# A change to a kernel

A Trainium2 kernel in Tile. Each change is traced through the code before it is run; then its result is given, and at the end why.

## The inputs

From the reference program:

~~~python
D_MODEL = 1024
BATCH = 1
SEQ = 2048
DEPTH = 1
N_META = 16
RWKV_HEADS = 8
RWKV_HEAD_DIM = 64
RWKV_DIM = RWKV_HEADS * RWKV_HEAD_DIM
DECAY_LORA = 64
AAA_LORA = 64
GATE_LORA = 128
RWKV_GN_EPS = RWKV_HEAD_DIM * 1e-5
ATTN_Q_HEADS = 8
ATTN_KV_HEADS = 2
ATTN_HEAD_DIM = 64
ATTN_GROUP = ATTN_Q_HEADS // ATTN_KV_HEADS
ATTN_DIM = ATTN_Q_HEADS * ATTN_HEAD_DIM
KV_DIM = ATTN_KV_HEADS * ATTN_HEAD_DIM
WINDOW = 128
BLOCK = 128
REL_BUCKETS = 32
REL_MAX_EXACT = 16
REL_MAX_DIST = 128
D_FF = 2816
CONV_WIDTH = 3
NORM_EPS = 1e-6
MASK_VALUE = -1e30
RWKV_IN = 3 * RWKV_DIM + DECAY_LORA + AAA_LORA + GATE_LORA
ATTN_IN = ATTN_DIM + 2 * KV_DIM
IN_DIM = RWKV_IN + ATTN_IN
MIX_DIM = RWKV_DIM + ATTN_DIM
kernel_name = "hymba_rwkv7_swa_convffn_layer"
_first_inputs = setup_inputs
_narrow_inputs = setup_inputs
~~~

The reference program's inputs, by name, type and shape:

~~~text
x: float32 [1, 2048, 1024]
meta_tokens: float32 [16, 1024]
rel_bias: float32 [32, 8]
norm1_w: float32 [1, 1024]
w_in: float32 [1, 1024, 2560]
shift_mu: float32 [1, 1792]
decay_w0: float32 [1, 512]
decay_up: float32 [1, 64, 512]
aaa_a0: float32 [1, 512]
aaa_up: float32 [1, 64, 512]
gate_up: float32 [1, 128, 512]
k_k: float32 [1, 512]
k_a: float32 [1, 512]
r_k: float32 [1, 8, 64]
lnx_w: float32 [1, 512]
lnx_b: float32 [1, 512]
q_norm_w: float32 [1, 64]
k_norm_w: float32 [1, 64]
sinks: float32 [1, 8]
w_out: float32 [1, 1024, 1024]
norm2_w: float32 [1, 1024]
w_up: float32 [1, 1024, 5632]
conv_w: float32 [1, 3, 5632]
conv_b: float32 [1, 5632]
w_down: float32 [1, 2816, 1024]
~~~

## The kernel

This version passes the check below. Parts that the changes do not touch are left out, as marked.

~~~python
import math
from contextlib import ExitStack
import numpy as np
import concourse.bass as bass
import concourse.tile as tile
from concourse import mybir
F32 = mybir.dt.float32
F32R = mybir.dt.float32r
I32 = mybir.dt.int32
AF = mybir.ActivationFunctionType
ALU = mybir.AluOpType
AX = mybir.AxisListType
PSUM = bass.MemoryType.PSUM
DRAM = bass.MemoryType.DRAM
D = 1024
SEQ = 2048
META = 16
FF = 2816
NFT = FF // 128
PAD = 48
TCKW = dict(schedule_with_timeline_sim=True)
NEG = -1e30
HDEC = 0.5 * math.exp(-0.5)
GROUPS = ([[(0, 64, 0), (64, 128, 1)]] + [[(0, 128, b), (128, 128, b + 1)] for b in range(2, 16, 2)]
          + [[(0, 128, 16)]])
ORDER = "B F0 P0 F1 P1 c1 K I0 F2 A00 P2 F3 P3 A01 A1 I1 j C0 N".split()
LAST = "B F0 P0 F1 P1 c1 F2 P2 I0 F3 K P3 I1 A0 C0 j C1 J".split()
FIRST = "B F0 P0 F1 P1 I0 K F2 A00 P2 F3 P3 A01 A1 c1 I1 j C0".split()
PARTS = [384, 384, 256]
HMAX = max(PARTS)
UB, TWB, RAWB, OPB, GHB, TB, CB, DB = 2, 5, 3, 4, 3, 2, 1, 2
WBUF, QKB = 5, 2
DOWN = 400
GN = 256
C_MU, C_W0, C_A0, C_KK, C_KA, C_RK, C_LNW, C_LNB = 0, 14, 18, 22, 26, 30, 34, 38
C_QN, C_KN, C_CW0, C_CW1, C_CW2, C_CB, C_SINK = 42, 43, 44, 88, 132, 176, 220
C_N1, C_N2 = 228, 236
N_COLS = 244
D_OMU, D_HW0, D_HA0, D_NKK, D_HKA, D_OKA, D_QN8 = 0, 14, 18, 22, 26, 30, 34
N_DCOLS = 35
def bc(ap, n, axis):
    shape = list(ap.shape)
    shape.insert(axis, n)
    return ap.unsqueeze(axis).to_broadcast(shape)
class Pools:
    def __init__(self, default, **pools):
        self.default, self.by_tag = default, {}
        for pool, tags in pools.values():
            self.by_tag.update((t, pool) for t in tags.split())
    def tile(self, shape, dtype, tag, **kw):
        return self.by_tag.get(tag, self.default).tile(shape, dtype, tag=tag, **kw)
class Queue:
    def __init__(self, tc):
        self.tc, self.nc, self.last = tc, tc.nc, None
    def _pin(self, ins):
        if self.last is not None:
            self.tc.add_manual_dep(
                ins.ins, self.last, mybir.DependencyInfo(mybir.DependencyClass.NoSync, mybir.DependencyReason.DATA),
                reason="queue order")
        self.last = ins.ins.name
    def matmul(self, *args, **kw):
        self._pin(self.nc.tensor.matmul(*args, **kw))
    def transpose(self, *args, **kw):
        self._pin(self.nc.tensor.transpose(*args, **kw))
class K:
    def __init__(self, tc, a, out, dbg):
        self.tc, self.nc, self.a, self.out, self.dbg = tc, tc.nc, a, out, dbg
        self.qa, self.qb, self.qc, self.qp, self.qf = [Queue(tc) for _ in range(5)]
    def rsqrt(self, pool, y, v, tag):
        nc = self.nc
        p, n = v.shape
        t = pool.tile([128, n], F32, tag=tag, name=tag, bufs=2)[0:p]
        yi, vi = y.bitcast(I32), v.bitcast(I32)
        nc.vector.tensor_scalar(yi, vi, 1, None, op0=ALU.arith_shift_right)
        nc.vector.tensor_scalar(yi, yi, -1.0, float(0x5F3759DF), op0=ALU.mult, op1=ALU.add)
        for _ in range(3):
            nc.vector.tensor_tensor(t, y, y, op=ALU.mult)
            nc.vector.scalar_tensor_tensor(t, t, -0.5, v, op0=ALU.mult, op1=ALU.mult)
            nc.vector.scalar_tensor_tensor(y, t, 1.5, y, op0=ALU.add, op1=ALU.mult)
    def norm_block(self, pool, xt, rows):
        nc = self.nc
        junk = pool.tile([128, D // 2], mybir.dt.bfloat16, tag="junk", name="junk", bufs=1)
        s2 = pool.tile([128, 2], F32, tag="ss", name="ss", bufs=2)[0:rows]
        ss, rs = s2[:, 0:1], pool.tile([128, 1], F32, tag="rs", name="rs", bufs=2)[0:rows]
        for h in range(2):
            nc.scalar.activation(junk[0:rows], xt[:, h * 512:h * 512 + 512], AF.Square, scale=1.0 / 32.0,
                                 accum_out=s2[:, h:h + 1])
        nc.vector.scalar_tensor_tensor(ss, ss, 1e-6, s2[:, 1:2], op0=ALU.add, op1=ALU.add)
        self.rsqrt(pool, rs, ss, "nwx")
        nc.vector.tensor_scalar(xt, xt, rs, None, op0=ALU.mult)
    def transpose_block(self, ptag, u, rows, nw, hi, lo, col):
        nc = self.nc
        for h in range(2):
            ps = self.psum.tile([128, 512], F32, tag=ptag, name="tp", bufs=4 if ptag == "up" else 2)
# ... lines 95 to 112 left out
    def wsplit(self, pool, src, shape, tag, rb=2, wb=2):
        nc = self.nc
        raw = pool.tile(shape, F32, tag="wraw", name="wraw", bufs=rb)
        nc.sync.dma_start(raw, src)
        hi = pool.tile(shape, F32R, tag=tag + "h", name=tag + "h", bufs=wb)
        lo = pool.tile(shape, F32R, tag=tag + "l", name=tag + "l", bufs=wb)
        nc.scalar.activation(hi, raw, AF.Copy)
        nc.gpsimd.tensor_tensor(lo, raw, hi.bitcast(F32), op=ALU.subtract)
        return hi, lo
    def weight(self, key, src, shape):
        nc = self.nc
        t = self.wp.tile([128, 2, 512], F32R, tag="w", name="w", bufs=WBUF)
# ... lines 125 to 128 left out
        raw = self.wp.tile([128, *shape], F32, tag="w", name="wraw", bufs=WBUF)
# ... lines 130 to 132 left out
        self.kept[key] = self.kp.tile([128, 2, 512], F32, tag=f"k{len(self.kept)}", name="kept")
        nc.sync.dma_start(self.kept[key], t.bitcast(F32))
        return hi, lo
    def mm3(self, out, lh, ll, rh, rl, start, stop):
        mm = self.qa.matmul
        mm(out, lh, rh, start=start, stop=False)
        mm(out, lh, rl, start=False, stop=False)
        mm(out, ll, rh, start=False, stop=stop)
    def dump(self, name, ap):
        if self.dbg and name in self.dbg:
            self.nc.sync.dma_start(self.dbg[name], ap)
    def constants(self, cp):
        nc, a = self.nc, self.a
        self.ident = cp.tile([128, 128], F32, name="ident")
        nc.sync.dma_start(self.ident, a["cst"][:, 0:128])
        self.cols = cp.tile([128, N_COLS], F32, name="cols")
        nc.sync.dma_start(self.cols, a["cols"])
        self.sums = cp.tile([128, 2, 17], F32, name="sums")
        nc.gpsimd.memset(self.sums, 1.0)
    def constants1(self, cp):
        nc, a, cols = self.nc, self.a, self.cols
        cst = cp.tile([128, 256], F32, name="cst")
        nc.sync.dma_start(cst, a["cst"][:, 256:512])
        self.bones, self.msmask = cst[:, 0:128], cst[:, 128:256]
        self.bones2 = cp.tile([128, 2], F32, name="bones2")
        nc.vector.tensor_copy(self.bones2, self.bones.rearrange("p (h d) -> p h d", h=2)[:, :, 0])
        d = self.dcols = cp.tile([128, N_DCOLS], F32, name="dcols")
# ... lines 160 to 166 left out
        self.dup = cp.tile([128, 512], F32, name="dup")
        nc.sync.dma_start(self.dup, a["dup"])
        self.gup = cp.tile([128, 512], F32, name="gup")
        nc.sync.dma_start(self.gup, a["gup"])
        self.reset = cp.tile([128, 4, 64], mybir.dt.bfloat16, name="reset")
        nc.gpsimd.memset(self.reset, 1.0)
        nc.gpsimd.memset(self.reset[:, :, 0:1], 0.0)
        self.last = cp.tile([128, 14], F32, name="last")
        nc.gpsimd.memset(self.last, 0.0)
        ap = lambda shape, dtype, name: self.sp.tile(shape, dtype, tag=name, name=name)
        self.kt = [ap([128, 272], F32, f"kt{i}") for i in range(4)]
        self.vb = [ap([128, 128], F32, f"vb{i}") for i in range(4)]
        self.metav = ap([64, 4, 128], F32, "metav")
        nc.gpsimd.memset(self.metav, 0.0)
        nc.gpsimd.memset(self.kt[1], 0.0)
        nc.gpsimd.memset(self.vb[0], 0.0)
        self.S = [self.wp.tile([128, 2, 64], F32, name=f"S{i}") for i in range(2)]
        for s in self.S:
            nc.gpsimd.memset(s, 0.0)
        self.bias = ap([128, 8, 272], F32, "bias")
        self.bias1, self.bias0 = [v.rearrange("p (h j) -> p h j", j=16) for v in (self.vb[3], self.vb[2][0:16])]
    def make_bias(self):
        nc, a, sp = self.nc, self.a, self.sp
        def scratch():
            return sp.tile([128, D], F32, tag="xt", name="xb", bufs=2)
        def bank():
            return self.psum.tile([128, 512], F32, tag="at", name="psb", bufs=2)
        anti = sp.tile([128, 4, 272], F32, tag="pr", name="anti", bufs=1)[:, 0, 0:128]
# ... lines 195 to 205 left out
        ed = self.dp.tile([8, 576], F32, name="ed")
        nc.sync.dma_start(ed, ext)
        def hankel(h0, hn, off, pn, n, pstep=1):
            ap = ed[h0:h0 + hn, off:off + n].unsqueeze(0).to_broadcast([pn, hn, n])
            l = [list(x) for x in ap.ap]
            l[0][0] = pstep
            return bass.AP(ap.tensor, ap.offset, l)
        def flip(dst, src, anti):
            ps = bank()
            n = src.shape[1]
            o = ps[0:dst.shape[0], 0:n]
            nc.tensor.matmul(o, anti, src, start=True, stop=True)
            nc.vector.tensor_copy(dst, o)
        for h0, hn in ((0, 3), (3, 3), (6, 2)):
            F = scratch()
# ... lines 221 to 227 left out
        F = scratch()
# ... lines 229 to 232 left out
    def phase1(self):
        tc, nc, a = self.tc, self.nc, self.a
        with ExitStack() as es:
            pool = lambda name, **kw: es.enter_context(tc.tile_pool(name=name, bufs=1, **kw))
            cp = pool("c1")
            self.sp = Pools(
                None,
                early=(pool("early"), "xh xl xt junk ss rs nwx sq th ta cs W Wi nkk r k v wa gd kb kss krn nwa rb"),
                att=(pool("att"), "kt0 kt1 kt2 kt3 vb0 vb1 vb2 vb3 metav bias "
                     "q qk qsq qs qr nwq pr pm ot pt0 pt1 pt2 m4 l4 e4 nt tt tm"),
                duo0=(pool("duo0"), "ar0 ms0 kbt0 vu0 TT0 gt0 gb0 wc0 tx0"),
                duo1=(pool("duo1"), "ar1 ms1 kbt1 vu1 TT1 gt1 gb1 wc1 tx1"))
            self.wp = self.sp.default = pool("late")
            self.psum = Pools(pool("psl", space=PSUM), early=(pool("pse", space=PSUM), "at fx"))
            self.dp = es.enter_context(tc.tile_pool(name="dp", bufs=2, space=DRAM))
            self.kp, self.kept = es.enter_context(tc.tile_pool(name="kp", bufs=1, space=DRAM)), {}
# ... lines 249 to 252 left out
    def begin(self, g):
        nc, sp = self.nc, self.sp
        blocks = GROUPS[g]
        n = sum(b[1] for b in blocks)
        xh = sp.tile([128, 8, GN], F32R, tag="xh", name="xh")
        xl = sp.tile([128, 8, GN], F32R, tag="xl", name="xl")
# ... lines 259 to 261 left out
        for off, rows, b in blocks:
            xt = sp.tile([128, D], F32, tag="xt", name="xt", bufs=2)
# ... lines 264 to 271 left out
    def outputs(self, tag, bufs):
        return [self.sp.tile([128, 4, GN], F32R, tag=tag + p, name=tag + p, bufs=bufs) for p in "hl"]
    def group(self, g, prev):
        ctx = dict(u=[None, None])
        self.final = ctx if g == len(GROUPS) - 1 else None
        for step in (LAST if g == len(GROUPS) - 1 else FIRST if g == 0 else ORDER):
            self.step(step, ctx, prev, g)
        return ctx
    def step(self, step, ctx, prev, g):
# ... lines 281 to 310 left out
        elif kind == "A":
            if i < len(ctx["blocks"]):
                self.attention_block(ctx["blocks"][i], ctx, [int(x) for x in step[2:]] or [0, 1])
        else:
            self.project(ctx)
    def duo(self, d):
        sp, nch = self.sp, self.nch
        return dict(
            gt=sp.tile([128, 2, GN], F32, tag=f"gt{d}", name="gt"),
            gb=sp.tile([128, 2, GN], F32, tag=f"gb{d}", name="gb"),
            wc=sp.tile([128, 2, 4], F32, tag=f"wc{d}", name="wc"),
            vu=sp.tile([128, 2, 4, 128], F32, tag=f"vu{d}", name="vu"),
            TT=sp.tile([128, 8, 64], F32, tag=f"TT{d}", name="TT"),
            tx=sp.tile([32, 8, 32], F32, tag=f"tx{d}", name="tx"),
            nd=self.dp.tile([2, 2, nch, 64, 64], F32, tag="nd", name="nd"),
            td=self.dp.tile([4 * nch, 2, 32, 32], F32, tag="td", name="td"),
            nch=nch, ar=[], ms=[], kbt=[])
    def gemm(self, t):
        nc, n = self.nc, self.n
        ps = self.psum.tile([128, 512], F32, tag="g", name="g", bufs=2)
        for kh in range(2):
            hi, lo = self.weight(("wt", t, kh), self.a["wt"][t, :, kh * 4:kh * 4 + 4], [4, 128])
            for kk in range(4):
                k = kh * 4 + kk
                self.mm3(ps[:, 0:GN], hi[:, kk, :], lo[:, kk, :], self.xh[:, k, :], self.xl[:, k, :], k == 0, k == 7)
        return ps[:, 0:n]
    def shifted(self, t, j, tag, bufs=1):
        nc, n = self.nc, self.n
        ps = self.gemm(t)
        o = self.sp.tile([128, GN], F32, tag=tag, name=tag, bufs=bufs)[:, 0:n]
        mu = self.cols[:, C_MU + j:C_MU + j + 1]
        nc.scalar.activation(o, ps, AF.Copy, scale=self.dcols[:, D_OMU + j:D_OMU + j + 1])
        nc.vector.scalar_tensor_tensor(o[:, 1:n], ps[:, 0:n - 1], mu, o[:, 1:n], op0=ALU.mult, op1=ALU.add)
        nc.vector.scalar_tensor_tensor(o[:, 0:1], self.last[:, j:j + 1], mu, o[:, 0:1], op0=ALU.mult, op1=ALU.add)
        nc.vector.tensor_copy(self.last[:, j:j + 1], ps[:, n - 1:n])
        return o
    def lora(self):
        nc = self.nc
        self.wa = self.shifted(0, 0, "wa", 1)
        nc.scalar.activation(self.wa[0:64], self.wa[0:64], AF.Tanh)
        self.gd = self.shifted(1, 1, "gd", 1)
        nc.scalar.activation(self.gd, self.gd, AF.Tanh, scale=0.5)
        nc.vector.tensor_scalar(self.gd, self.gd, 0.5, 0.5, op0=ALU.mult, op1=ALU.add)
    def block_sums(self, sq, ps, off):
        for b, (o, rows, _) in enumerate(self.blocks):
            self.qf.matmul(ps[0:rows, off + 2 * b:off + 2 * b + 2], sq[:, o:o + rows], self.bones2,
                                  start=True, stop=True)
    def spread(self, src, nb, idx):
        nc, sp, n = self.nc, self.sp, self.n
        ps = self.psum.tile([128, 512], F32, tag="fx", bufs=2, name="spr")
        for b, (o, rows, _) in enumerate(self.blocks):
            rb = sp.tile([128, 2, 64], F32, tag="rb", name="rb", bufs=2)
            nc.scalar.activation(rb[0:rows], bc(src[0:rows, idx(b):idx(b) + 2], 64, 2), AF.Copy)
            self.qf.transpose(ps[:, o:o + rows], rb.rearrange("p h d -> p (h d)")[0:rows],
                                self.ident[0:rows, 0:rows])
        return ps[:, 0:n]
    def features(self, i, u):
        nc, sp, n, nch = self.nc, self.sp, self.n, self.nch
        cols, dcols = self.cols, self.dcols
        col = lambda c: cols[:, c + i:c + i + 1]
        dcol = lambda c: dcols[:, c + i:c + i + 1]
        V, A, P, T = nc.vector, nc.scalar, nc.gpsimd, self.qf
        def tmp(tag, bufs=1):
            return sp.tile([128, GN], F32, tag=tag, name=tag, bufs=bufs)[:, 0:n]
        def ch(ap):
            return ap.rearrange("p (c t) -> p c t", t=64)
        fs = slice(i * 128, i * 128 + 128)
        pz = self.psum.tile([128, 512], F32, tag="fx", bufs=2, name="pz")[:, 0:n]
        T.matmul(pz, self.dup[0:64, fs], self.wa[0:64], start=True, stop=True)
        th = tmp("th")
        A.activation(th, pz, AF.Tanh, bias=dcol(D_HW0), scale=0.5)
        pa = self.psum.tile([128, 512], F32, tag="fx", bufs=2, name="pa")[:, 0:n]
        T.matmul(pa, self.dup[64:128, fs], self.wa[64:128], start=True, stop=True)
        ta = tmp("ta")
        A.activation(ta, pa, AF.Tanh, bias=dcol(D_HA0), scale=0.5)
        pg = self.psum.tile([128, 512], F32, tag="fx", bufs=2, name="pg")[:, 0:n]
# ... lines 387 to 389 left out
        V.tensor_scalar(th, th, 1.0, None, op0=ALU.add)
        cs = th
        V.tensor_tensor_scan(cs, self.reset.rearrange("p c t -> p (c t)")[:, 0:n], th, 0.0, op0=ALU.mult, op1=ALU.add)
        W = sp.tile([128, 4, 65], F32, tag="W", name="W")[:, 0:nch]
# ... lines 394 to 396 left out
        A.activation(Wi, cs, AF.Exp, scale=HDEC)
# ... lines 398 to 402 left out
        sq = tmp("sq")
        A.activation(sq, k, AF.Square, scale=col(C_KK))
        nb = len(self.blocks)
        pss = self.psum.tile([128, 512], F32, tag="fx", bufs=2, name="pss")
        self.block_sums(sq, pss, 0)
        ss = sp.tile([128, 6], F32, tag="kss", name="kss", bufs=2)[:, 0:2 * nb]
        rn = sp.tile([128, 6], F32, tag="krn", name="krn", bufs=2)[:, 0:2 * nb]
# ... lines 410 to 413 left out
        V.scalar_tensor_tensor(nkk, k, dcol(D_NKK), pn, op0=ALU.mult, op1=ALU.mult)
        t2 = tmp("sq")
        A.activation(t2, ta, AF.Identity, bias=dcol(D_OKA), scale=dcol(D_HKA))
        V.tensor_scalar(ta, ta, 0.5, 0.5, op0=ALU.mult, op1=ALU.add)
        P.tensor_tensor(k, k, t2, op=ALU.mult)
        ar = sp.tile([128, 4, 128], F32, tag=f"ar{i // 2}", name="ar", bufs=2)[:, 0:nch]
        kb = sp.tile([128, 4, 128], F32, tag="kb", name="kb", bufs=1)[:, 0:nch]
# ... lines 421 to 425 left out
        V.scalar_tensor_tensor(r, r, col(C_RK), k, op0=ALU.mult, op1=ALU.mult)
        pb = self.psum.tile([128, 512], F32, tag="fx", bufs=2, name="pb")[:, 0:n]
        T.matmul(pb, self.bones, r, start=True, stop=True)
        gb = u["gb"][:, e, 0:n]
        V.tensor_tensor(gb, pb, v, op=ALU.mult)
        V.scalar_tensor_tensor(gb, gb, col(C_LNB), gt, op0=ALU.add, op1=ALU.mult)
        u["ar"].append(ar)
        u["kb"], u["v"] = kb, v
    def take_sums(self, dst, src, w, eps, scale, op):
        nc = self.nc
        if self.g == 0:
            nc.vector.memset(dst[64:128, 0:w], 1.0)
            nc.vector.tensor_scalar(dst[0:64, 0:w], src[0:64, 0:w], scale, eps, op0=ALU.mult, op1=op)
            nc.vector.tensor_scalar(dst[:, w:], src[:, w:], scale, eps, op0=ALU.mult, op1=op)
        else:
            nc.vector.tensor_scalar(dst, src, scale, eps, op0=ALU.mult, op1=op)
    def prep(self, i, u):
        nc, sp, nch = self.nc, self.sp, self.nch
        V, A, P, T = nc.vector, nc.scalar, nc.gpsimd, self.qp
        e = i % 2
        ar, kb, v = u["ar"][e], u["kb"], u["v"]
        ms = sp.tile([128, 2, 4, 128], F32, tag=f"ms{i // 2}", name="ms", bufs=2)[:, :, 0:nch]
        hss = [slice(0, 64), slice(64, 128)]
        def banks(name):
            return [self.psum.tile([128, 512], F32, tag="at", bufs=2, name=name) for _ in range(2)]
# ... lines 451 to 456 left out
        for hd, ps in enumerate(pss):
# ... lines 458 to 461 left out
        kbt = sp.tile([128, 4, 128], F32, tag=f"kbt{i // 2}", name="kbt", bufs=2)[:, 0:nch]
        ps = self.psum.tile([128, 512], F32, tag="at", bufs=2, name="vp")
        pv = ps.rearrange("p (c t) -> p c t", t=128)
# ... lines 465 to 468 left out
        ps = self.psum.tile([128, 512], F32, tag="at", bufs=2, name="kbtp")
        pv = ps.rearrange("p (c t) -> p c t", t=128)
# ... lines 471 to 473 left out
        for hd, hs in enumerate(hss):
# ... lines 475 to 477 left out
    def invert(self, d, u):
        nc, sp, nch = self.nc, self.sp, u["nch"]
        V, P = nc.vector, nc.gpsimd
        H = 4 * nch
        np_ = 8 * H
        nt = sp.tile([128, 32, 32], F32, tag="nt", name="nt")
        tt = sp.tile([128, 8, 32], F32, tag="tt", name="tt")
        tm = sp.tile([128, 80], F32, tag="tm", name="tm")
# ... lines 486 to 498 left out
        for b in range(2):
            for q in range(4):
                p0 = (b * 4 + q) * H
                nc.sync.dma_start(tdw[b, q], tt[p0:p0 + H])
        TT, G = u["TT"], 2 * nch
        tdr = u["td"].rearrange("x b m i -> b m x i")
        for hd in range(2):
            p0, xs = 64 * hd, slice(hd * G, hd * G + G)
            nc.sync.dma_start(TT[p0:p0 + 32, 0:G, 0:32], tdr[0][:, xs])
            nc.sync.dma_start(TT[p0 + 32:p0 + 64, 0:G, 32:64], tdr[1][:, xs])
            P.memset(TT[p0 + 32:p0 + 64, 0:G, 0:32], 0.0)
        nc.sync.dma_start(u["tx"][:, 0:G], tdr[1][:, G:2 * G])
    def chain(self, d, u, ctx):
        if ctx is self.final:
            with self.tc.high_priority(300):
                self.chain_(d, u, ctx)
        else:
            self.chain_(d, u, ctx)
    def chain_(self, d, u, ctx):
        nc, sp, n, nch = self.nc, self.sp, ctx["n"], ctx["nch"]
        V, A, P, T = nc.vector, nc.scalar, nc.gpsimd, self.qb
        S, TT, ar, wc, ms, kbt, vu = self.S[d], u["TT"], u["ar"], u["wc"], u["ms"], u["kbt"], u["vu"]
        G = 2 * nch
        units = [(e, hd, slice(hd * 64, hd * 64 + 64)) for e in range(2) for hd in range(2)]
        def ma_tile(name):
            return self.psum.tile([128, 512], F32, tag="ma", name=name, bufs=1)
        T1 = xx = sp.tile([128, 16, 32], F32, tag="yt", name="T1")
        rows = [(slice(64, 96), slice(32, 64), slice(0, 32)), (slice(0, 32), slice(0, 32), slice(32, 64))]
        ps = ma_tile("xp")
        for hd, (rt, rx, ro) in enumerate(rows):
            V.transpose(T1[rt, 8 * hd:8 * hd + G, :], TT[64 * hd:64 * hd + 32, 0:G, 0:32])
        for x in range(G):
            for hd, (rt, rx, ro) in enumerate(rows):
                T.matmul(ps[rx, x * 32:x * 32 + 32], ms[x // nch][rt, hd, x % nch, 32:64], T1[rt, 8 * hd + x, :],
                         start=True, stop=True)
        V.tensor_copy(xx[0:64, 0:G, :], ps[0:64, 0:G * 32].rearrange("p (j c) -> p j c", c=32))
        ps = ma_tile("tp2")
        for x in range(G):
            for hd, (rt, rx, ro) in enumerate(rows):
                T.matmul(ps[ro, x * 32:x * 32 + 32], xx[rx, x, :], u["tx"][:, x] if hd else TT[32:64, x, 32:64],
                         start=True, stop=True)
        pv = ps[:, 0:G * 32].rearrange("p (j c) -> p j c", c=32)
        V.tensor_copy(TT[0:32, 0:G, 32:64], pv[0:32])
        A.activation(TT[64:96, 0:G, 32:64], pv[32:64], AF.Copy)
        nb2 = (nch + 1) // 2
        yt = sp.tile([128, 2, 256], F32, tag="yt", name="yt")
        if nch % 2:
            P.memset(yt[64:128, nb2 - 1, :], 0.0)
        for c in range(nch):
            ma = ma_tile("ma")
            cb = self.psum.tile([128, 512], F32, tag="cb", name="cb", bufs=1)
# ... lines 550 to 553 left out
            z = sp.tile([128, 128], F32, tag="z", name="z", bufs=1)
# ... lines 555 to 567 left out
            sw = sp.tile([128, 2, 64], F32, tag="sw", name="sw", bufs=1)
# ... lines 569 to 577 left out
        mean = sp.tile([128, 8], F32, tag="gm", name="gm")[:, 0:nh]
        rstd = sp.tile([128, 8], F32, tag="gr", name="gr")[:, 0:nh]
        var = sp.tile([128, 8], F32, tag="gv", name="gv")[:, 0:nh]
        ysq = sp.tile([128, 2, 256], F32, tag="yy", name="ysq")[:, 0:nb2]
        V.tensor_reduce(mean, yv, axis=AX.X, op=ALU.add)
        V.tensor_scalar(mean, mean, 1.0 / 64.0, None, op0=ALU.mult)
        V.tensor_tensor(yv, yv, bc(mean, 64, 2), op=ALU.subtract)
# ... lines 585 to 588 left out
        V.tensor_tensor(yv, yv, bc(rstd, 64, 2), op=ALU.mult)
        ps = ma_tile("yp")
# ... lines 591 to 593 left out
        yy = sp.tile([128, 2, 256], F32, tag="yy", name="yy")[:, :, 0:n]
# ... lines 595 to 601 left out
    def attention_features(self):
        nc, sp = self.nc, self.sp
        V, A, P, T = nc.vector, nc.scalar, nc.gpsimd, self.qf
        bl = [(off, rows, b) if b else (PAD, META, 0) for off, rows, b in self.blocks]
        def gemm(name, src, n):
            pss = [self.psum.tile([128, 512], F32, tag="g", name="g", bufs=2) for _ in bl]
            m = src.shape[2]
            for t in range(8 // m):
                hi, lo = self.weight((name, t), src[t], [m, n])
                for kk in range(m):
                    k = t * m + kk
                    for (off, rows, b), ps in zip(bl, pss):
                        self.mm3(ps[0:rows, 0:n], self.xh[:, k, off:off + rows], self.xl[:, k, off:off + rows],
                                 hi[:, kk, :], lo[:, kk, :], k == 0, k == 7)
            return pss
        self.q = sp.tile([128, 4, GN], F32, tag="q", name="q")
        pq = gemm("q", self.a["wq"], 512)
        qks = []
        for (off, rows, b), ps in zip(bl, pq):
            qk = sp.tile([128, 640], F32, tag="qk", name="qk", bufs=QKB)[0:rows]
            A.activation(qk[:, 0:512], ps[0:rows], AF.Copy)
            qks.append(qk)
        pkv = gemm("kv", self.a["wkv"], 256)
        for (off, rows, b), ps, qk in zip(bl, pkv, qks):
            A.activation(qk[:, 512:640], ps[0:rows, 0:128], AF.Copy)
            V.tensor_copy(self.vb[b % 4] if b else self.metav[0:16, 0, :], ps[0:rows, 128:256])
            for h in range(1, 4) if b == 0 else ():
                nc.sync.dma_start(self.metav[16 * h:16 * h + 16, h, :], self.metav[0:16, 0, :])
            sq = sp.tile([128, 640], F32, tag="qsq", name="qsq")[0:rows]
            A.activation(sq, qk, AF.Square)
            ss = sp.tile([128, 10], F32, tag="qs", name="qs", bufs=2)[0:rows]
            rn = sp.tile([128, 10], F32, tag="qr", name="qr", bufs=2)[0:rows]
            V.tensor_reduce(ss, sq.rearrange("p (h d) -> p h d", d=64), axis=AX.X, op=ALU.add)
            V.tensor_scalar(ss, ss, 1.0 / 64.0, 1e-6, op0=ALU.mult, op1=ALU.add)
            self.rsqrt(sp, rn, ss, "nwq")
            qv = qk.rearrange("p (h d) -> p h d", d=64)
            P.tensor_tensor(qv, qv, bc(rn, 64, 2), op=ALU.mult)
            ps = self.psum.tile([128, 512], F32, tag="fx", bufs=2, name="qt")
            pv = ps.rearrange("p (i t) -> p i t", i=4)[:, :, 0:rows]
            for i in range(4):
                T.transpose(pv[:, i, :], qk[:, i * 128:i * 128 + 128], self.ident[0:rows, 0:rows])
            A.activation(self.q[:, :, off:off + rows], pv, AF.Copy, scale=self.dcols[:, D_QN8:D_QN8 + 1])
            ps = self.psum.tile([128, 512], F32, tag="fx", bufs=2, name="kt")
            T.transpose(ps[:, 0:rows], qk[:, 512:640], self.ident[0:rows, 0:rows])
            to = [(self.kt[b % 4], 144), (self.kt[(b + 1) % 4], 16)] if b else [(kt, 0) for kt in self.kt]
            for kt, c in to:
                A.activation(kt[:, c:c + rows], ps[:, 0:rows], AF.Copy, scale=self.cols[:, C_KN:C_KN + 1])
    def attention_block(self, blk, ctx, halves):
        nc, sp = self.nc, self.sp
        V, A, P, T = nc.vector, nc.scalar, nc.gpsimd, self.qc
        off, rows, b = blk
        kt, vb = self.kt[b % 4], self.vb[b % 4]
        nk = 272
        q0, nq = off, 128
        if b == 0:
            nk, q0, nq = 16, PAD, 16
        vprev = self.vb[(b - 1) % 4]
        if halves[0] == 0:
            self.ot = sp.tile([128, 4, 2, 64], F32, tag="ot", name="ot")[0:nq]
        for j in halves:
            js = slice(j * 64, j * 64 + 64)
            pr = sp.tile([128, 4, 272], F32, tag="pr", name="pr", bufs=1)
            m4 = sp.tile([128, 4], F32, tag="m4", name="m4", bufs=2)[0:nq]
            l4 = sp.tile([128, 4], F32, tag="l4", name="l4", bufs=2)[0:nq]
            e4 = sp.tile([128, 4], F32, tag="e4", name="e4", bufs=2)[0:nq]
            sink = self.cols[0:nq, C_SINK + 4 * j:C_SINK + 4 * j + 4]
            for h in range(4):
                hh = 4 * j + h
                ps = self.psum.tile([128, 512], F32, tag="at", name="ps", bufs=2)
                T.matmul(ps[0:nq, 0:nk], self.q[js, h, q0:q0 + nq], kt[js, 0:nk], start=True, stop=True)
                if b == 1:
                    V.tensor_tensor(pr[:, h, 0:16], ps[:, 0:16], self.bias1[:, hh, :], op=ALU.add)
                    P.memset(pr[:, h, 16:144], NEG)
                    V.tensor_tensor(pr[:, h, 144:272], ps[:, 144:272], self.bias[:, hh, 144:272], op=ALU.add)
                    V.tensor_reduce(m4[:, h:h + 1], pr[:, h, :], axis=AX.X, op=ALU.max)
                    V.tensor_tensor(m4[:, h:h + 1], m4[:, h:h + 1], sink[:, h:h + 1], op=ALU.max)
                else:
                    bt = self.bias0[:, hh, :] if b == 0 else self.bias[:, hh, :]
                    V.tensor_tensor_reduce(pr[0:nq, h, 0:nk], ps[0:nq, 0:nk], bt, 1.0, sink[:, h:h + 1],
                                           ALU.add, ALU.max, m4[:, h:h + 1])
            V.tensor_tensor(e4, sink, m4, op=ALU.subtract)
# ... lines 683 to 688 left out
            pt0 = sp.tile([64, 128], F32, tag="pt0", name="pt0")
            ps = self.psum.tile([128, 512], F32, tag="at", name="pt", bufs=2)
# ... lines 691 to 695 left out
            else:
                po0, pv = pt0, ps[0:64, 0:128]
                pm = sp.tile([128, 4, 16], F32, tag="pm", name="pm")
# ... lines 699 to 702 left out
            for c in range(2 if b else 0):
                ps = self.psum.tile([128, 512], F32, tag="at", name="pt", bufs=2)
                for h in range(4):
                    T.transpose(ps[:, h * 128:h * 128 + 128], pr[:, h, 16 + c * 128:144 + c * 128], self.ident)
                pt = sp.tile([128, 512], F32, tag="pt%d" % (c + 1), name="pt%d" % (c + 1))
# ... lines 708 to 712 left out
            ps = self.psum.tile([128, 512], F32, tag="at", name="po", bufs=2)
# ... lines 714 to 723 left out
        if halves[-1] == 1:
            ps = self.psum.tile([128, 512], F32, tag="at", name="pf", bufs=2)
# ... lines 726 to 731 left out
    def project(self, ctx):
        nc, sp = self.nc, self.sp
        V = nc.vector
        bl = [(off, rows, 2 + (b - 1) * 128) if b else (62, 2, 0) for off, rows, b in ctx["blocks"]]
        for halves in ([[0], [1]] if len(bl) == 2 else [[0, 1]]):
            pss = {h: [self.psum.tile([128, 512], F32, tag="g", name="o", bufs=2) for _ in bl] for h in halves}
# ... lines 738 to 745 left out
            for half in halves:
                hs = slice(half * 512, half * 512 + 512)
                for (off, rows, row), ps in zip(bl, pss[half]):
                    t = sp.tile([128, 512], F32, tag="xr", name="xr", bufs=2)
# ... lines 750 to 753 left out
                    junk = sp.tile([128, 512], mybir.dt.bfloat16, tag="jk2", name="jk2", bufs=1)
# ... lines 755 to 757 left out
    def begin2(self, i, r0, up, nw, ops):
        nc = self.nc
        V, A, P = nc.vector, nc.scalar, nc.gpsimd
# ... lines 761 to 763 left out
        ss = up.tile([128, 13], F32, tag="ss", name="ss", bufs=2)[:, 0:nr]
        rs = up.tile([128, 13], F32, tag="rs", name="rs", bufs=2)[:, 0:nr]
# ... lines 766 to 768 left out
        def load(m, row, rows):
            u = up.tile([128, D], F32, tag="u", name="u", bufs=UB)[0:rows]
# ... lines 771 to 774 left out
            for h in range(2):
                ps = self.psum.tile([128, 512], F32, tag="up", name="tp")
# ... lines 777 to 782 left out
        def combine(q, col, rows):
            a11, a12, a21, a22 = q
            def tmp():
                return up.tile([128, 4, 128], F32, tag="tw", name="tw", bufs=TWB)[:, :, 0:rows]
            def put(o, src, eng):
                hi, lo = [x[:, :, col:col + rows] for x in ops[o]]
                A.activation(hi, src, AF.Copy)
                eng.tensor_tensor(lo, src, hi.bitcast(F32), op=ALU.subtract)
# ... lines 791 to 815 left out
    def phase2(self):
        tc, nc, a = self.tc, self.nc, self.a
        V, A, P = nc.vector, nc.scalar, nc.gpsimd
        cols = self.cols
        self.qa, self.qf = Queue(tc), Queue(tc)
        with ExitStack() as es:
            pool = lambda name, bufs=1, **kw: es.enter_context(tc.tile_pool(name=name, bufs=bufs, reuse_waits="tile", **kw))
            up = pool("u2")
            self.psum = Pools(pool("dn2", 4, space=PSUM), up=(pool("up2", 4, space=PSUM), "up"))
            nw = up.tile([128, D], F32, name="nw")
            nc.sync.dma_start(nw, a["n2"].unsqueeze(0).to_broadcast([128, D]))
            self.halo = up.tile([128, 2, 2, 4, 2], F32, name="halo")
            self.tail = up.tile([128, NFT, 2, 2], F32, name="tail")
            self.kp, self.kept = es.enter_context(tc.tile_pool(name="kp2", bufs=1, space=DRAM)), {}
# ... lines 830 to 832 left out
            def operands(i):
                if i and PARTS[i] == PARTS[i - 1]:
                    return ops
                oes.close()
                op = oes.enter_context(tc.tile_pool(name="o2", bufs=1, reuse_waits="tile"))
                self.oplace = (op, OPB + 2) if PARTS[i] < HMAX else (wp, OPB)
                return [[op.tile([128, 4, PARTS[i] + 2], F32R, name=f"a{p}{o}") for p in "hl"] for o in range(7)]
# ... lines 840 to 843 left out
            for i, half in enumerate(PARTS):
                N = half if i else half + 2
                nb = half // 64
                acc = []
                for b in range(nb):
                    acc.append(ac.tile([128, D], F32, tag=f"acc{b}", name=f"acc{b}"))
                    nc.sync.dma_start(acc[b], self.h2[r0 + 2 + b * 128:r0 + 130 + b * 128])
                grp = []
                for f in range(NFT):
                    gh = lp.tile([128, 2 * HMAX], F32R, tag="gh", name="gh", bufs=GHB)
                    gl = lp.tile([128, 2 * HMAX], F32R, tag="gl", name="gl", bufs=GHB)
                    cs = self.up_products(f, N, up, wp, sp, ops)
                    for t in range(2):
                        ts = []
                        for z in range(2):
                            c = cs[2 * t + z]
                            o = sp.tile([128, HMAX], F32, tag=f"t{z}", name=f"t{z}", bufs=TB)[:, 0:half]
# ... lines 861 to 886 left out
    def down(self, grp, acc, r0, last):
        nc = self.nc
        for b, t in enumerate(acc):
            bs = slice(b * 128, b * 128 + 128)
            for h in range(2):
                hs = slice(h * 512, h * 512 + 512)
                ps = self.psum.tile([128, 512], F32, tag="dn", name="dn")
# ... lines 894 to 899 left out
    def up_products(self, f, N, up, wp, sp, ops):
        nc = self.nc
        V, A, P = nc.vector, nc.scalar, nc.gpsimd
# ... lines 903 to 905 left out
        for z in range(2):
            raw = wp.tile([128, 8, 128], F32, tag="wraw", name="wraw", bufs=RAWB)
# ... lines 908 to 914 left out
        def comb(x, y):
            if not first:
                return None
            t = up.tile([128, 4, 128], F32, tag="tw", name="tw", bufs=TWB)
            V.tensor_tensor(t, x, y, op=ALU.subtract)
            return t
        def product(o, w):
            pool, bufs = self.oplace
            t = pool.tile([128, 2, 4, 128], F32R, tag="o", name="o", bufs=bufs)
# ... lines 924 to 926 left out
            else:
                A.activation(hi, w, AF.Copy)
                P.tensor_tensor(lo, w, hi.bitcast(F32), op=ALU.subtract)
                if o in (2, 3, 4, 5):
                    d = self.kept[o, f] = self.kp.tile([128, 2, 4, 128], F32, tag=f"k{o}_{f}", name="kept2")
                    nc.sync.dma_start(d, t.bitcast(F32))
            ps = self.psum.tile([128, 512], F32, tag="up", name="up")[:, 0:N]
# ... lines 934 to 937 left out
        def tile_(tag):
            t = sp.tile([128, HMAX + 2], F32, tag=tag, name=tag, bufs=CB)
            return t, t[:, h0:h0 + N]
        def before(t, src):
            if h0:
                P.tensor_copy(t[:, 0:2], src)
# ... lines 944 to 946 left out
        tt = V.tensor_tensor
# ... lines 948 to 955 left out
        tt(c11, p2, u, op=add)
        p6 = product(4, t2)
        tt(u, p6, u, op=add)
# ... lines 959 to 961 left out
        tt(u4, p5, u, op=add)
# ... lines 963 to 965 left out
        tt(c22, p7, u4, op=add)
        tt(u, p7, u, op=add)
        p3 = product(6, b22)
        tt(u4, p3, u4, op=add)
        t4 = comb(t2, b21)
        p4 = product(2, t4)
        tt(u, u, p4, op=sub)
# ... lines 973 to 977 left out
    def run(self):
        tc = self.tc
        with tc.tile_pool(name="c0", bufs=1) as cp, tc.tile_pool(name="hd", bufs=1, space=DRAM) as hp:
            self.h2 = hp.tile([2050, D], F32, name="h2")
            self.constants(cp)
            self.phase1()
            self.dump("h2", self.h2)
            self.phase2()
def _bucket(d):
    d = np.maximum(d, 0)
    df = np.maximum(d, 16).astype(np.float32)
    large = 16 + (np.log(df / np.float32(16)) / np.float32(math.log(8.0)) * np.float32(16)).astype(np.int32)
    return np.where(d < 16, d, np.minimum(large, 31))
def _constants():
# ... lines 992 to 1019 left out
    for e in range(3):
        H = 4 * (e + 2)
# ... lines 1022 to 1038 left out
    def c(v):
        return v.reshape(-1, 128).T
    def gv(v):
        return v.reshape(2, NFT, 128).transpose(1, 0, 2).reshape(2 * NFT, 128).T
    mu = f["shift_mu"][0]
    cols = np.concatenate([
        c(mu[np.concatenate([np.arange(1536, 1792), np.arange(0, 1536)])]),
        c(f["decay_w0"][0]), c(f["aaa_a0"][0]), c(f["k_k"][0]), c(f["k_a"][0]), c(f["r_k"][0].reshape(-1)),
        c(f["lnx_w"][0]), c(f["lnx_b"][0]),
        np.concatenate([f["q_norm_w"][0]] * 2)[:, None], np.concatenate([f["k_norm_w"][0]] * 2)[:, None],
        gv(f["conv_w"][0][0]), gv(f["conv_w"][0][1]), gv(f["conv_w"][0][2]), gv(f["conv_b"][0]),
# ... lines 1050 to 1057 left out
def kernel(**inputs):
# ... lines 1059 to 1062 left out
    for name, arr in _prepare(inputs).items():
        arrays[f"in_{name}"] = arr
        aps[name] = nc.dram_tensor(f"in_{name}", arr.shape, mybir.dt.from_np(arr.dtype), kind="ExternalInput").ap()
    out = nc.dram_tensor("out_0", (SEQ, D), F32, kind="ExternalOutput").ap()
# ... lines 1067 to 1071 left out
~~~

## The check

Each version is built for the chip and then run in the instruction-level simulator with its race detector on. The run must end, and the outputs must be finite and agree with the reference within bounds. A version can fail by a data race, a semaphore race, a deadlock, NaN or inf, wrong values, a read of memory that it has not written, or a refusal by the build. The simulator fills memory that was never written with NaN and refuses most reads of bytes that still belong to an earlier tile. Tile gives a tile its slot at its first write; tiles of one tag take their slots in the order in which the code first writes them, while other ready work may be reordered; a deadlock over slots is found when the kernel is built.

## Change 1, to the kernel above

~~~diff
--- before.py
+++ after.py
@@ -29,7 +29,7 @@
 PARTS = [384, 384, 256]
 HMAX = max(PARTS)
 UB, TWB, RAWB, OPB, GHB, TB, CB, DB = 2, 5, 3, 4, 3, 2, 1, 2
-WBUF, QKB = 5, 2
+WBUF, QKB = 5, 1
 DOWN = 400
 GN = 256
 C_MU, C_W0, C_A0, C_KK, C_KA, C_RK, C_LNW, C_LNB = 0, 14, 18, 22, 26, 30, 34, 38
@@ -174,11 +174,15 @@
         self.last = cp.tile([128, 14], F32, name="last")
         nc.gpsimd.memset(self.last, 0.0)
         ap = lambda shape, dtype, name: self.sp.tile(shape, dtype, tag=name, name=name)
-        self.kt = [ap([128, 272], F32, f"kt{i}") for i in range(4)]
+        self.kt = [ap([128, 272], F32R, f"kt{i}") for i in range(4)]
+        self.kl = [ap([128, 272], F32R, f"kl{i}") for i in range(4)]
         self.vb = [ap([128, 128], F32, f"vb{i}") for i in range(4)]
         self.metav = ap([64, 4, 128], F32, "metav")
         nc.gpsimd.memset(self.metav, 0.0)
-        nc.gpsimd.memset(self.kt[1], 0.0)
+        zero = self.sp.tile([128, 4, 272], F32, tag="pr", name="zero", bufs=1)[:, 0]
+        nc.gpsimd.memset(zero, 0.0)
+        for t in (self.kt[1], self.kl[1]):
+            nc.scalar.activation(t, zero, AF.Copy)
         nc.gpsimd.memset(self.vb[0], 0.0)
         self.S = [self.wp.tile([128, 2, 64], F32, name=f"S{i}") for i in range(2)]
         for s in self.S:
@@ -238,8 +242,8 @@
             self.sp = Pools(
                 None,
                 early=(pool("early"), "xh xl xt junk ss rs nwx sq th ta cs W Wi nkk r k v wa gd kb kss krn nwa rb"),
-                att=(pool("att"), "kt0 kt1 kt2 kt3 vb0 vb1 vb2 vb3 metav bias "
-                     "q qk qsq qs qr nwq pr pm ot pt0 pt1 pt2 m4 l4 e4 nt tt tm"),
+                att=(pool("att"), "kt0 kt1 kt2 kt3 kl0 kl1 kl2 kl3 ql vb0 vb1 vb2 vb3 metav bias "
+                     "q qk qs qr nwq pr pm ot pt0 pt1 pt2 m4 l4 e4 nt tt tm"),
                 duo0=(pool("duo0"), "ar0 ms0 kbt0 vu0 TT0 gt0 gb0 wc0 tx0"),
                 duo1=(pool("duo1"), "ar1 ms1 kbt1 vu1 TT1 gt1 gb1 wc1 tx1"))
             self.wp = self.sp.default = pool("late")
@@ -614,7 +618,8 @@
                         self.mm3(ps[0:rows, 0:n], self.xh[:, k, off:off + rows], self.xl[:, k, off:off + rows],
                                  hi[:, kk, :], lo[:, kk, :], k == 0, k == 7)
             return pss
-        self.q = sp.tile([128, 4, GN], F32, tag="q", name="q")
+        self.q = sp.tile([128, 4, GN], F32R, tag="q", name="q")
+        self.ql = sp.tile([128, 4, GN], F32R, tag="ql", name="ql")
         pq = gemm("q", self.a["wq"], 512)
         qks = []
         for (off, rows, b), ps in zip(bl, pq):
@@ -627,7 +632,7 @@
             V.tensor_copy(self.vb[b % 4] if b else self.metav[0:16, 0, :], ps[0:rows, 128:256])
             for h in range(1, 4) if b == 0 else ():
                 nc.sync.dma_start(self.metav[16 * h:16 * h + 16, h, :], self.metav[0:16, 0, :])
-            sq = sp.tile([128, 640], F32, tag="qsq", name="qsq")[0:rows]
+            sq = sp.tile([128, 4, 272], F32, tag="pr", name="qsq", bufs=1).rearrange("p h j -> p (h j)")[0:rows, 0:640]
             A.activation(sq, qk, AF.Square)
             ss = sp.tile([128, 10], F32, tag="qs", name="qs", bufs=2)[0:rows]
             rn = sp.tile([128, 10], F32, tag="qr", name="qr", bufs=2)[0:rows]
@@ -640,17 +645,23 @@
             pv = ps.rearrange("p (i t) -> p i t", i=4)[:, :, 0:rows]
             for i in range(4):
                 T.transpose(pv[:, i, :], qk[:, i * 128:i * 128 + 128], self.ident[0:rows, 0:rows])
-            A.activation(self.q[:, :, off:off + rows], pv, AF.Copy, scale=self.dcols[:, D_QN8:D_QN8 + 1])
+            qn = self.dcols[:, D_QN8:D_QN8 + 1]
+            qh = self.q[:, :, off:off + rows]
+            A.activation(qh, pv, AF.Copy, scale=qn)
+            V.scalar_tensor_tensor(self.ql[:, :, off:off + rows], pv, qn, qh.bitcast(F32), op0=ALU.mult, op1=ALU.subtract)
             ps = self.psum.tile([128, 512], F32, tag="fx", bufs=2, name="kt")
             T.transpose(ps[:, 0:rows], qk[:, 512:640], self.ident[0:rows, 0:rows])
-            to = [(self.kt[b % 4], 144), (self.kt[(b + 1) % 4], 16)] if b else [(kt, 0) for kt in self.kt]
-            for kt, c in to:
-                A.activation(kt[:, c:c + rows], ps[:, 0:rows], AF.Copy, scale=self.cols[:, C_KN:C_KN + 1])
+            kn = self.cols[:, C_KN:C_KN + 1]
+            for x, c in [(b % 4, 144), ((b + 1) % 4, 16)] if b else [(x, 0) for x in range(4)]:
+                kh = self.kt[x][:, c:c + rows]
+                A.activation(kh, ps[:, 0:rows], AF.Copy, scale=kn)
+                V.scalar_tensor_tensor(self.kl[x][:, c:c + rows], ps[:, 0:rows], kn, kh.bitcast(F32), op0=ALU.mult,
+                                       op1=ALU.subtract)
     def attention_block(self, blk, ctx, halves):
         nc, sp = self.nc, self.sp
         V, A, P, T = nc.vector, nc.scalar, nc.gpsimd, self.qc
         off, rows, b = blk
-        kt, vb = self.kt[b % 4], self.vb[b % 4]
+        kt, kl, vb = self.kt[b % 4], self.kl[b % 4], self.vb[b % 4]
         nk = 272
         q0, nq = off, 128
         if b == 0:
@@ -668,7 +679,10 @@
             for h in range(4):
                 hh = 4 * j + h
                 ps = self.psum.tile([128, 512], F32, tag="at", name="ps", bufs=2)
-                T.matmul(ps[0:nq, 0:nk], self.q[js, h, q0:q0 + nq], kt[js, 0:nk], start=True, stop=True)
+                qh, ql = [q[js, h, q0:q0 + nq] for q in (self.q, self.ql)]
+                T.matmul(ps[0:nq, 0:nk], qh, kt[js, 0:nk], start=True, stop=False)
+                T.matmul(ps[0:nq, 0:nk], qh, kl[js, 0:nk], start=False, stop=False)
+                T.matmul(ps[0:nq, 0:nk], ql, kt[js, 0:nk], start=False, stop=True)
                 if b == 1:
                     V.tensor_tensor(pr[:, h, 0:16], ps[:, 0:16], self.bias1[:, hh, :], op=ALU.add)
                     P.memset(pr[:, h, 16:144], NEG)
~~~

### Trace

1. The hunks in order.
 - `WBUF, QKB = 5, 1`: tag `qk` drops from two slots to one.
 - `constants1`: `kt0..3` become F32R and new `kl0..3` [128,272] F32R appear. A `zero` tile on tag `pr` feeds ACT copies into `kt[1]` and `kl[1]`.
 - `phase1`: `kl0..3` and `ql` join pool `att`; `qsq` leaves.
 - `attention_features`, allocation: `q` becomes F32R and `ql` is new.
 - `attention_features`, squares: `sq` moves to tag `pr`, a view of [rows,640].
 - `attention_features`, writes: q is split into `q`/`ql` and k into `kt`/`kl`, each by an ACT copy and a V subtract.
 - `attention_block`: one F32 matmul becomes three F32R matmuls into the same `at` bank.

2. Zero tile: who writes it, and is its slot free? `nc.gpsimd.memset(zero, 0.0)` fills [128,272] of a [128,4,272] tile, and two ACT copies read exactly that part. The next `pr` tile is `anti` in `make_bias`, first written later in the code. The readers of `zero` need only the memset, so its slot is released. `kt[1]` and `kl[1]` are written over 0:272. Closed by `for t in (self.kt[1], self.kl[1])`.

3. Are all bytes of `kl` written before reads? With b=0, x runs 0..3 at c=0 and writes columns 0:16 of all four. With b=1, `kl[1]` gets 144:272 and `kl[2]` gets 16:144. Block 0 reads 0:16 of `kl[0]`. Block 1 reads 0:272 of `kl[1]`, whose 16:144 are zeros. With b=2, `kl[2]` gets 144:272 and is complete. With b=15, `kl[3]` gets 144:272 and `kl[0]` gets 16:144, ready for b=16, which adds 144:272. Coverage equals that of `kt`; the loop pairs `(b % 4, 144), ((b + 1) % 4, 16)` close it.

4. `ql`: group 0 writes columns 48:64 (off=PAD, rows 16) and 64:192. Block 0 reads q0=48, nq=16, and block 1 reads 64:192. A full group writes 0:128 and 128:256. Every read is covered.

5. Are the new operands legal? The V subtract has one PSUM tensor (`pv` or `ps`), one SBUF tensor (`qh.bitcast(F32)` or `kh.bitcast(F32)`) and a [128,1] scalar. The PSUM page of the Trainium skill allows VectorE at most one tensor input from PSUM and says pointer scalars do not count. Only one is used here. Outputs are 4-byte in SBUF. Scores take 272 fp32 = 1088 bytes, inside one 2 KiB bank. The flags are start on the first matmul only and stop on the third, so `qh*kh + qh*kl + ql*kh` accumulates in order. Both operands of each matmul are F32R.

6. `sq` on `pr`: 4*272 = 1088 elements, and 640 are used. `sq` for block 0 is written by `Square` and last read by `V.tensor_reduce`, before block 1's `sq` in the code. Its release needs no later `pr` tile. A preceding attention half ends its `pr` use within `attention_block`. No cycle comes from this tag in the printed lines.

7. Space per partition: plus 4*1088 for `kl`, plus 4096 for `ql`, minus 2560 for `qsq`, minus 2560 for one `qk` slot, gives +3328 bytes. Pool totals depend on omitted lines, so no total can be formed.

8. `QKB = 1`: can two `qk` tiles be needed at once? Take group 0: blocks (0,64,0) and (64,128,1) give `bl = [(48,16,0), (64,128,1)]`, two entries. `pss` of the q gemm takes both slots of tag `g` (`bufs=2`); call these pq0 and pq1. The loop `for (off, rows, b), ps in zip(bl, pq)` then makes qk0, writes it from pq0, appends it to `qks`, makes qk1 and writes it from pq1. With one slot, the first write of qk1 needs qk0 released.

9. When is qk0 released? Its later accessors sit after the kv gemm: `A.activation(qk[:, 512:640], ps[0:rows, 0:128], AF.Copy)`, the Square, `P.tensor_tensor(qv, ...)`, four q transposes and the k transpose. The first reads pkv0, the finished kv product of block 0. So qk1's first write waits on pkv0 having passed its k=7 `stop`.

10. Can pkv0 finish first? The kv gemm allocates two more `g` tiles. pkv0 takes pq0's slot, free once qk0's copy has read it. pkv1 needs pq1's slot, whose reader is the copy into qk1. The gemm interleaves blocks inside each k: for k=0 it issues three matmuls on pkv0, then three on pkv1, and only then k=1. Through `mm3` all go by `self.qa.matmul`, and `_pin` ties each to the one before. Hence pkv0's k=1..7 products stand behind pkv1's k=0 products.

11. The cycle: the qk1 copy waits for qk0's slot; qk0's release waits for the copy out of pkv0; pkv0's last product waits, by the pin, for pkv1's first product; pkv1's first product waits for pq1's slot; pq1's release waits for the qk1 copy. Could reordering break it? The pins are recorded edges, first writes of one tag keep code order, and both slot counts are fixed, so no choice of ready work helps. Formerly qk1 had its own slot, pq1 was drained at once, and the chain was open. The middle groups have two blocks as well. The last group, `[(0, 128, 16)]`, has one block and would be free of it, but group 0 comes first.

12. `step`'s body is left out, but `attention_features` is the only printed writer of `q` and `qk` and needs both blocks of its group, so the cycle does not depend on where the call sits.

13. Weighing: the split arithmetic, coverage and bank use hold in the printed lines. The single `qk` slot with two tiles live across the kv gemm closes a slot cycle on every schedule, before anything is simulated. The forecast is a deadlock over slots found while the kernel is built, at the first two-block group.

Verdict before the run: it deadlocks (chance of passing: 3 in 100).

### Result

The version deadlocked.

~~~text
DeadlockException: Deadlock detected!
Tile xr_4265 (needed by I-4266, InstDMACopy from kernel.py::765) is waiting for a slot of tag 'xr' (without tag= or offset=, a tile's tag is its name) of pool 'late' (bufs=2); all of that tag's slots are held by xr_4147, xr_4153.
Tile xt_4496 (needed by I-4497, InstDMACopy from kernel.py::272) is waiting for a slot of tag 'xt' (without tag= or offset=, a tile's tag is its name) of pool 'early' (bufs=2); all of that tag's slots are held by xt_2213, xt_2260.
Tile W_1507 (needed by I-1508, InstMemset from kernel.py::398) is waiting for a slot of tag 'W' (without tag= or offset=, a tile's tag is its name) of pool 'early' (bufs=1); all of that tag's slots are held by W_1228.
Tile qk_1050 (needed by I-1051, InstActivation from kernel.py::627) is waiting for a slot of tag 'qk' (without tag= or offset=, a tile's tag is its name) of pool 'att' (bufs=1); all of that tag's slots are held by qk_1048.
Tile g_1053 (needed by I-1064, InstMatmult from kernel.py::62) is waiting for a slot of tag 'g' (without tag= or offset=, a tile's tag is its name) of pool 'psl' (bufs=2); all of that tag's slots are held by g_1052, g_943.
Tile tt_3172 (needed by I-3182, InstDMACopy from kernel.py::495) is waiting for a slot of tag 'tt' (without tag= or offset=, a tile's tag is its name) of pool 'att' (bufs=1); all of that tag's slots are held by tt_1948.
Tile w_1235 (needed by I-1238, InstActivation from kernel.py::131) is waiting for a slot of tag 'w' (without tag= or offset=, a tile's tag is its name) of pool 'late' (bufs=5); all of that tag's slots are held by w_1054, w_1073, w_1092, w_1111, wraw_1236.
If the tiles on a line above must be live at the same time, raise bufs= for their tag or give some of them another tag.
  line 1081, in kernel: with tile.TileContext(nc, **TCKW) as tc:
~~~

## Trying a fix

Steps 8 to 11 found it: `qk_1050` waits for `qk_1048` (`bufs=1`), and `g_1053` for `g_943`. The repair here releases the first `qk` before the kv gemm; normalising q and k separately does so and keeps `QKB` at 1.

~~~diff
--- before.py
+++ after.py
@@ -621,20 +621,12 @@
         self.q = sp.tile([128, 4, GN], F32R, tag="q", name="q")
         self.ql = sp.tile([128, 4, GN], F32R, tag="ql", name="ql")
-        pq = gemm("q", self.a["wq"], 512)
-        qks = []
-        for (off, rows, b), ps in zip(bl, pq):
-            qk = sp.tile([128, 640], F32, tag="qk", name="qk", bufs=QKB)[0:rows]
-            A.activation(qk[:, 0:512], ps[0:rows], AF.Copy)
-            qks.append(qk)
-        pkv = gemm("kv", self.a["wkv"], 256)
-        for (off, rows, b), ps, qk in zip(bl, pkv, qks):
-            A.activation(qk[:, 512:640], ps[0:rows, 0:128], AF.Copy)
-            V.tensor_copy(self.vb[b % 4] if b else self.metav[0:16, 0, :], ps[0:rows, 128:256])
-            for h in range(1, 4) if b == 0 else ():
-                nc.sync.dma_start(self.metav[16 * h:16 * h + 16, h, :], self.metav[0:16, 0, :])
-            sq = sp.tile([128, 4, 272], F32, tag="pr", name="qsq", bufs=1).rearrange("p h j -> p (h j)")[0:rows, 0:640]
+        def normed(src, rows, heads):
+            w = heads * 64
+            qk = sp.tile([128, 512], F32, tag="qk", name="qk", bufs=QKB)[0:rows, 0:w]
+            A.activation(qk, src, AF.Copy)
+            sq = sp.tile([128, 4, 272], F32, tag="pr", name="qsq", bufs=1).rearrange("p h j -> p (h j)")[0:rows, 0:w]
             A.activation(sq, qk, AF.Square)
-            ss = sp.tile([128, 10], F32, tag="qs", name="qs", bufs=2)[0:rows]
-            rn = sp.tile([128, 10], F32, tag="qr", name="qr", bufs=2)[0:rows]
+            ss = sp.tile([128, 10], F32, tag="qs", name="qs", bufs=2)[0:rows, 0:heads]
+            rn = sp.tile([128, 10], F32, tag="qr", name="qr", bufs=2)[0:rows, 0:heads]
             V.tensor_reduce(ss, sq.rearrange("p (h d) -> p h d", d=64), axis=AX.X, op=ALU.add)
             V.tensor_scalar(ss, ss, 1.0 / 64.0, 1e-6, op0=ALU.mult, op1=ALU.add)
@@ -642,4 +634,8 @@
             qv = qk.rearrange("p (h d) -> p h d", d=64)
             P.tensor_tensor(qv, qv, bc(rn, 64, 2), op=ALU.mult)
+            return qk
+        pq = gemm("q", self.a["wq"], 512)
+        for (off, rows, b), ps in zip(bl, pq):
+            qk = normed(ps[0:rows], rows, 8)
             ps = self.psum.tile([128, 512], F32, tag="fx", bufs=2, name="qt")
             pv = ps.rearrange("p (i t) -> p i t", i=4)[:, :, 0:rows]
@@ -650,6 +646,12 @@
             A.activation(qh, pv, AF.Copy, scale=qn)
             V.scalar_tensor_tensor(self.ql[:, :, off:off + rows], pv, qn, qh.bitcast(F32), op0=ALU.mult, op1=ALU.subtract)
+        pkv = gemm("kv", self.a["wkv"], 256)
+        for (off, rows, b), ps in zip(bl, pkv):
+            qk = normed(ps[0:rows, 0:128], rows, 2)
+            V.tensor_copy(self.vb[b % 4] if b else self.metav[0:16, 0, :], ps[0:rows, 128:256])
+            for h in range(1, 4) if b == 0 else ():
+                nc.sync.dma_start(self.metav[16 * h:16 * h + 16, h, :], self.metav[0:16, 0, :])
             ps = self.psum.tile([128, 512], F32, tag="fx", bufs=2, name="kt")
-            T.transpose(ps[:, 0:rows], qk[:, 512:640], self.ident[0:rows, 0:rows])
+            T.transpose(ps[:, 0:rows], qk, self.ident[0:rows, 0:rows])
             kn = self.cols[:, C_KN:C_KN + 1]
             for x, c in [(b % 4, 144), ((b + 1) % 4, 16)] if b else [(x, 0) for x in range(4)]:
~~~

Each `qk` now ends at its own transposes, before the next is first written, so both q banks drain before the kv gemm and the cycle is open. Each head keeps its arithmetic. The tile shrinks to 512 elements, so the change adds about 2,800 bytes per partition instead of 3328. What remains open is whether that total fits and whether the F32R score products pass. A pass is more likely than not. Chance of passing: 77 in 100.

The patched version passed the check.

The build and the simulated check now pass; the patched version was not run on a chip. The patch cures the fault. It keeps the split scores and `QKB` at 1, and gives up the joint normalisation of q and k: each block now runs two square, sum and `rsqrt` sequences. Another place to mend is `QKB` itself, but its second slot would cost 2560 bytes at the old width, which would have to be saved elsewhere. "Both q banks drain before the kv gemm" holds in code order; no pin demands it of the schedule. The two `g` slots demand only that each q bank is drained before the kv bank that takes its slot is first written, and that is enough to open the cycle.

## Why change 1 failed

The deciding rule comes from the check's description: a tile takes its slot at its first write, first writes of one tag keep code order, and the message shows that the slot stays held while uses are outstanding. Before the change `QKB` was 2. Each of a group's two blocks had its own `qk` tile, so the second q product could be drained without waiting for the kv gemm. The other waits in the message are likely work stalled behind this one.

On a chip. The build stops while the instructions are being ordered, so no program exists and nothing reaches a chip.

The trace in hindsight. The forecast was right. Steps 8 to 11 decided it, and they hold. The run shows one schedule stuck in the cycle; that no reordering escapes it rests on the argument of step 11. Step 7's total rests on left-out lines; the patched version, which adds about 2,800 bytes instead of 3328, fits. Step 12 rightly set the left-out body of `step` aside. The build stopped before the failing version could test steps 3 to 5 in the simulator. The patched version keeps the split, the coverage and the score products, and its pass bears those steps out for the check, though no run tested a hunk alone.

To carry over. When a tag's `bufs` is cut, count the tiles of that tag that are live across a later product, and check whether freeing the first needs a slot, in PSUM or in SBUF, that only the second's write would release. Include pinned queue order and loops that interleave blocks in that count. Where space is short, ending each tile's use before the later product can replace the second slot.
